# A change to a kernel

A Trainium2 kernel in Tile. Each change is traced through the code before it is run; then its result is given, and at the end why.

## The inputs

From the reference program:

~~~python
D_MODEL = 1024
BATCH = 1
SEQ = 256
DEPTH = 1
PLE_DIM = 256
D_POOL = 512
POOL_WINDOWS = (2, 4, 8, 16)
N_POOL_GROUPS = len(POOL_WINDOWS)
POOL_GROUP = D_POOL // N_POOL_GROUPS
D_ATTN = D_MODEL - D_POOL
N_HEADS = 8
HEAD_DIM = D_ATTN // N_HEADS
MOBA_BLOCK = 256
MOBA_TOPK = 3
Q_CHUNK = 32
NUM_BUCKETS = 32
MAX_DISTANCE = 128
D_FF = 2816
CONV_WIDTH = 3
EPS = 1e-6
D_IN = D_POOL + 3 * D_ATTN
DEPTH_2 = 2
N_MEM = 256
N_MIXERS = 3
HEAD_DIM_2 = 64
MIX_HEADS = 12
MIX_WIDTH = MIX_HEADS * HEAD_DIM_2
XA_HEADS = 4
XA_WIDTH = XA_HEADS * HEAD_DIM_2
OUT_IN = MIX_WIDTH + XA_WIDTH
ROPE_THETA = 500000.0
ROT_DIM = HEAD_DIM_2 // 4
LN_EPS = 1e-5
RMS_EPS = 1e-6
DEEPNORM_ALPHA = (2.0 * DEPTH_2) ** 0.25
DEEPNORM_BETA = (8.0 * DEPTH_2) ** -0.25
NSA_KV_HEADS = 4
NSA_GROUP = MIX_HEADS // NSA_KV_HEADS
NSA_KV_WIDTH = NSA_KV_HEADS * HEAD_DIM_2
CMP_LEN = 32
CMP_STRIDE = 16
CMP_HIDDEN = 128
SEL_BLOCK = 64
SEL_TOPK = 16
WINDOW = 512
NSA_QBLOCK = 32
MLA_Q_RANK = 256
def setup_inputs(seed=0):
    out = dict(first_inputs(seed))
    for name, value in second_inputs(seed + 1).items():
        if name != "x":
            out[name + "_2"] = value
    return out
def setup_inputs(seed=0):
    import zlib
    import numpy as np
    out = dict(_drawn_inputs(seed))
    spreads = {}
    factors = {'conv_b': 3.584,
     'nsa_cmp_pe_2': 6.227,
     'mla_q_norm_2': 8.0,
     'mla_kv_norm_2': 8.0,
     'moe_b_grp_2': 6.314,
     'moe_b_exp_2': 8.0}
    for name, (base, spread) in spreads.items():
        noise = np.random.default_rng([zlib.crc32(name.encode()), seed]).standard_normal(out[name].shape)
        drawn = base * np.exp(spread * noise) if base else spread * noise
        out[name] = __import__('jax').numpy.asarray(drawn.astype(out[name].dtype))
    for name, factor in factors.items():
        out[name] = (out[name] * factor).astype(out[name].dtype)
    return out
~~~

## The kernel

This version passes the check below. Parts that the changes do not touch are left out, as marked.

~~~python
import bisect
import math
from contextlib import ExitStack, contextmanager
import numpy as np
import concourse.bass as bass
import concourse.tile as tile
from concourse import mybir
from concourse.bass import ds
F32 = mybir.dt.float32
F32R = mybir.dt.float32r
BF = mybir.dt.bfloat16
I32 = mybir.dt.int32
# ... lines 13 to 15 left out
S = 256
D = 1024
# ... lines 18 to 20 left out
def _columns(parts):
    at, c = {}, 0
    for name, a in parts:
        at[name] = (c, c + a.shape[1])
        c += a.shape[1]
    return at, np.ascontiguousarray(np.concatenate([a for _, a in parts], 1).astype(np.float32))
# ... lines 27 to 31 left out
def _constants():
    p = np.arange(128)
    causal = np.where(p[None, :] <= p[:, None], 0.0, NEG)
    before = (p[:, None] < p[None, :]).astype(np.float32)
# ... lines 36 to 42 left out
    fn = (np.float32(500000.0) ** (-np.arange(0, 16, 2, dtype=np.float32) / np.float32(16))).astype(np.float32)
    fm = (np.float32(10000.0) ** (-np.arange(0, 32, 2, dtype=np.float32) / np.float32(32))).astype(np.float32)
    for m in range(128):
        j = m % 64
        if j < 16:
            inv_n[m], sgn_n[m], rot_n[m] = fn[j % 8], (-1.0 if j < 8 else 1.0), 1.0
# ... lines 49 to 64 left out
    at, blob = _columns([
# ... lines 66 to 72 left out
    return at, blob, buckets
# ... lines 74 to 76 left out
def _layout(i):
# ... lines 78 to 80 left out
    for l in range(2):
        rb[:20, l] = np.concatenate([f("moe_b_grp_2")[l], f("moe_b_exp_2")[l]])
        w = np.concatenate([f("moe_w_grp_2")[l], f("moe_w_exp_2")[l]], 1)
        rw.append(w.reshape(8, 128, 20).transpose(1, 0, 2).reshape(128, 160))
    pe = f("nsa_cmp_pe_2")[0].reshape(2, 16, 128).transpose(2, 0, 1).reshape(128, 32)
    at, vecs = _columns([
# ... lines 87 to 91 left out
    a = {
        "cblob": CBLOB, "buckets": BUCKETS, "vecs": vecs,
        "x": f("x")[0], "xT": f("x")[0].T, "pT": f("p")[0, 0].T, "memT": f("mem_2")[0].T,
        "positions": f("positions_2").astype(np.int32), "rel_bias": f("rel_bias"),
        "rbrow": rb[:20].T, "rows": np.concatenate([f("g_mix_post"), f("g_ffn_post"), f("ln_g_2").reshape(4, D), f("ln_b_2").reshape(4, D)], 0),
        "w_in": f("w_in")[0], "w_pool": f("w_pool")[0], "w_out": f("w_out")[0], "w_up": f("w_up")[0],
        "w_down": f("w_down")[0], "w_ple": f("w_ple")[0], "w_ple_gate": f("w_ple_gate")[0],
        "nsa_w_in": f("nsa_w_in_2")[0], "cmp_w1": f("nsa_cmp_w1_2")[0], "mla_w_in": f("mla_w_in_2")[0],
        "mla_w_uq": f("mla_w_uq_2")[0], "mla_w_ukv": f("mla_w_ukv_2")[0], "mem_w_kv": f("mem_w_kv_2"),
        "w_out2": f("w_out_2"), "moe_w_gate": f("moe_w_gate_2"), "moe_w_up": f("moe_w_up_2"),
        "moe_w_down": f("moe_w_down_2"),
    }
    return {k: np.ascontiguousarray(v) for k, v in a.items()}, at
class Tile:
    def __init__(self, kind, size, room, dt=F32):
        self.kind, self.size, self.room, self.dt, self.log = kind, size, room, dt, []
# ... lines 108 to 117 stand in the diff
    def __getattr__(self, op):
        return lambda *a, **k: self.plan.record([(self, op, a, k)])
class Plan:
    HOP = 0.2
    SAME = {"DVE": 0.13, "ACT": 0.15, "POOL": 0.06, "PE": 0.0, "SP": 0.0}
# ... lines 123 to 128 stand in the diff
    UNIT = 256
# ... lines 130 to 136 stand in the diff
        self.tensor, self.vector = Engine(self, "PE", nc.tensor), Engine(self, "DVE", nc.vector)
# ... lines 138 to 153 stand in the diff
        self.placed.append(Tile(kind, size, room, dt))
        dims, step = [[size, 128]], size
# ... lines 156 to 170 stand in the diff
                self.spans[key] = self.tc.nc.alloc_sbuf_tensor_at(
                    f"span{len(self.spans)}", [128, t.room * self.UNIT], F32, offset=self.arena_at + t.base * 4)
            whole = self.spans[key]
        n = whole.shape[1]
# ... lines 175 to 181 stand in the diff
        if t is None:
            return None, 0
        if t.size == 0:
            return t, 1
        key = (t.size, offset, tuple(tuple(x) for x in ap.ap))
        if key not in self.cells:
            p0, np_ = offset // t.size, ap.ap[0][1]
            off = np.array([offset % t.size])
            for s, n in ap.ap[1:]:
                off = (off[:, None] + s * np.arange(n if s else 1)[None, :]).ravel()
            row = 0
            for c in np.unique(off * 64 // t.size):
                row |= 1 << int(c)
            bits = 0
            for b in range(p0 // 32, (p0 + np_ - 1) // 32 + 1):
                bits |= row << (64 * b)
# ... lines 198 to 200 left out
    def cost(eng, op, a, k):
        n = a[0].free_size()
        psum = any(isinstance(x, bass.AP) and x.space == bass.MemoryType.PSUM for x in a)
        if op.startswith("dma"):
            return 1.0 if eng == "POOL" else 0.06
        if eng == "PE":
            moving = a[2] if op == "matmul" else a[1]
            passes = 2 if op == "transpose" else 4 if moving.dtype == F32 else 1
            half = a[0].shape[0] <= 64 and n > 128
# ... lines 210 to 212 left out
        held = sum(isinstance(x, bass.AP) and x.free_size() == 1 for x in (a[2:4] if op == "tensor_scalar" else a[2:3]))
        if eng == "ACT":
            held = sum(isinstance(k.get(x), bass.AP) for x in ("scale", "bias"))
            return (0.052 if psum else 0.094) + 0.00083 * n + 0.093 * held + (0.34 if "accum_out" in k else 0.0)
        if eng == "POOL":
            return {"memset": 0.04 + 0.00104 * n, "tensor_copy": 0.12 + 0.0034 * n,
                    "tensor_scalar": 0.33 + 0.00083 * n if held else 0.15 + 0.0034 * n}.get(op, 0.15 + 0.0021 * n)
        fast = op in ("tensor_copy", "tensor_scalar") and not psum
        return 0.069 + (0.061 * held if op in ("tensor_scalar", "scalar_tensor_tensor") else 0.0) + (0.00052 if fast else 0.00104) * n
    def record(self, alts, reads=None, writes=None, name="ALL", cost=2.0, fn=None):
        if fn is None:
            _, op, a, k = alts[0]
            writes = [a[0]] + ([k["accum_out"]] if "accum_out" in k else [])
            reads = [x for x in list(a[1:]) + [v for n, v in k.items() if n != "accum_out"] if isinstance(x, bass.AP)]
        g = self.joint
        if g is None or not g:
            o = Op(len(self.ops), len(self.ops))
            self.ops.append(o)
            if g is not None:
                g.append(o)
            if fn is not None:
                o.alts = [(name, cost, [fn])]
# ... lines 235 to 241 stand in the diff
            o = g[0]
            (e, n, a, k), = alts
            en, c, calls = o.alts[0]
            assert e.name == en
            calls.append((e.real, n, a, k))
            o.alts[0] = (en, c + self.cost(e.name, n, a, k), calls)
        for aps, wr in ((reads, False), (writes, True)):
            for ap in aps:
                t, bits = self.area(ap)
                if t is None:
                    continue
                keep = []
                for p, w, b in t.log:
                    if b & bits and (w or wr) and p is not o:
                        o.deps.add(p)
                    if not (wr and b & ~bits == 0 and p is not o):
                        keep.append((p, w, b))
                if not any(p is o and w == wr and bits & ~b == 0 for p, w, b in keep):
                    keep.append((o, wr, bits))
                t.log = keep
                if t not in o.tiles:
                    o.tiles.append(t)
        return o
    @contextmanager
    def group(self):
        self.joint = []
        yield
        self.joint = None
    @contextmanager
    def filler(self, later=10 ** 6):
        self.later = later
        yield
        self.later = 0
    def either(self, *alts):
        return self.record(list(alts))
    def order(self):
# ... lines 278 to 284 stand in the diff
        version = dict.fromkeys(total, 0)
        kinds = {}
        for o in reversed(ops):
            for d in o.deps:
                d.rank = min(d.rank, o.rank)
        for o in ops:
            o.left = len(o.deps)
            for d in o.deps:
                d.succ.append(o)
            for t in o.tiles:
                if t.first is None:
# ... lines 296 to 302 stand in the diff
        for p, u in use.items():
            assert u.max() <= total[p], (p, int(u.max()), int(u.argmax()))
        engines = ["PE", "DVE", "ACT", "POOL", "SP", "ALL"]
        free = {e: 0.0 for e in engines}
        cand = {e: [] for e in engines}
        front, wire, out, now = 0, 0.0, [], 0.0
        ranks = sorted((o.rank, o.pos) for o in ops)
        lead = 0
        def offer(o):
            for e, _, _ in o.alts:
                bisect.insort(cand[e], (o.rank, o.pos, o))
        for o in ops:
            if o.left == 0:
                offer(o)
        def place(p, r, taken_p, at):
            if p != "arena":
                ok = np.flatnonzero(~taken_p)
                if not len(ok):
                    return None
                i = ok[np.argmin(when[p][ok])]
                return when[p][i], int(i)
            m = len(taken_p) // r
            busy = taken_p[:m * r].reshape(m, r).any(1)
            late = when[p][:m * r].reshape(m, r).max(1)
            ok = np.flatnonzero(~busy)
            if not len(ok):
                return None
            late = np.maximum(late[ok], at)
            keys = [-ok if r < 8 else ok]
            for size in (8, 4, 2):
                if size > r:
                    q = -(-len(taken_p) // size)
                    part = np.append(taken_p, np.ones(q * size - len(taken_p), bool)).reshape(q, size).any(1)
                    keys.append(~part[ok * r // size])
            i = np.lexsort(keys + [late])[0]
            return late[i], int(ok[i]) * r
        def room(o, at):
            new = [t for t in o.tiles if t.kind and not t.live]
            if not new:
                return 0.0, []
            far = o.rank > ranks[lead][0] + self.CLOSE and o.pos > front + self.HEAD
            key = (far, front) + tuple(version[space(t)] for t in new)
            if o.bad == key:
                return None
            need = {}
            for t in new:
                need[space(t)] = need.get(space(t), 0) + t.room
            for t in new:
                p = space(t)
                if t.first > front and (use[p][front:t.first] > total[p] - need[p] - self.MARGIN.get(p, 0)).any():
                    o.bad = key
                    return None
                if far and t.kind in self.FAR:
                    if t.kind in ("ps", "tiny"):
                        full = (~taken[p]).sum() - need[p] < self.FAR[t.kind]
                    else:
                        full = kinds.get(t.kind, 0) >= self.FAR[t.kind]
                    if full:
                        o.bad = key
                        return None
            spots, time = [], 0.0
            marks = {p: taken[p].copy() if len(new) > 1 or far else taken[p] for p in need}
            for t in new:
                p = space(t)
                s = place(p, t.room, marks[p], at)
                if s is None:
                    o.bad = key
# ... lines 370 to 373 left out
                spots.append((t, s[1]))
            if far and "arena" in need:
                left = ~marks["arena"]
                if left.sum() < o.spare or left[:len(left) // 8 * 8].reshape(-1, 8).all(1).sum() < 2:
                    o.bad = key
                    return None
            return time, spots
        def near(o, e):
            return max([t + self.HOP for b in o.tiles if b.kind == "ps" for x, t in b.ends.items() if x != e], default=0.0)
        ticks = {}
        def stream(s, c):
            while c > 1e-9:
                i = int(s / self.TICK + 1e-9)
                rate = 1.0 if ticks.get(i - 1, 0.0) >= 0.375 * self.TICK else 0.5
                use = min((i + 1) * self.TICK - s, c / rate)
# ... lines 389 to 395 stand in the diff
                f = max(free.values()) if e == "ALL" else free[e]
                for _, _, o in cand[e][:self.LOOK]:
                    s = max(f, o.ready)
                    if best is not None and s >= best[0] or low is not None and s > low + self.NEAR:
                        continue
                    r = room(o, s)
                    if r is None:
                        continue
                    s = max(s, r[0], near(o, e))
                    if o.bytes:
                        s = max(s, wire - self.QUEUE)
                    picks.append((s, o.rank, o, r[1]))
                    if low is None or s < low:
                        low = s
                    if s <= f:
                        break
                if not picks:
                    continue
                s, _, o, spots = min((q for q in picks if q[0] <= low + self.NEAR), key=lambda q: q[1])
                if best is None or s < best[0]:
                    best = (s, e, o, spots)
            if best is None:
                print("STUCK front", front, "lead", ranks[lead], "t", max(free.values()), {p: (~v).sum() for p, v in taken.items()}, kinds)
                for e in engines:
                    for _, _, q in cand[e][:6]: print(" ", e, q.rank, q.pos, q.alts[0][2][0][1:2] if not callable(q.alts[0][2][0]) else "fn", q.bad, [(t.kind, t.live, t.room, t.first, t.last) for t in q.tiles if t.kind], [int(use[space(t)][front:t.first].max()) for t in q.tiles if t.kind and not t.live and t.first > front])
# ... lines 421 to 426 stand in the diff
                    free[x] = end
            else:
                free[e] = end
            if o.bytes:
                wire = max(wire, end + 1.3) + o.bytes * 2.778e-6
                end = wire + 0.9
            o.done, o.end = True, end
            for a in o.alts:
                cand[a[0]].remove((o.rank, o.pos, o))
            for t, i in spots:
                p = space(t)
                t.live, t.base = True, i * {"arena": self.UNIT, "tiny": 16, "ps": 0}[p]
                t.at = i
                taken[p][i:i + t.room] = True
                kinds[t.kind] = kinds.get(t.kind, 0) + 1
# ... lines 442 to 444 left out
            for t in o.tiles:
                t.left -= 1
                t.end = max(t.end, end)
                t.ends[e] = end
                if t.left == 0 and t.kind:
                    p = space(t)
                    taken[p][t.at:t.at + t.room] = False
                    when[p][t.at:t.at + t.room] = t.end + self.HOP
                    kinds[t.kind] -= 1
                    use[p][front:t.last + 1] -= t.room
                    version[p] += 1
            while front < n and ops[front].done:
                front += 1
            while lead < n - 1 and ops[ranks[lead][1]].done:
                lead += 1
            for q in o.succ:
                q.left -= 1
                lag = self.SAME.get(e, self.HOP) if all(a[0] == e for a in q.alts) and not o.bytes else self.HOP
                q.ready = max(q.ready, end + lag)
                if q.left == 0:
                    offer(q)
            out.append((s, e, c, o, calls))
        self.out = out
        return out
    def emit(self):
        real = self.real
        for _, _, _, _, calls in self.order():
            for call in calls:
                if callable(call):
                    call()
                else:
                    eng, op, a, k = call
                    getattr(eng, op)(*[real(x) for x in a], **{n: real(x) for n, x in k.items()})
ARENA = 190
TINY = 64
class K:
    def __init__(self, es, tc, A, vat, dbg):
# ... lines 482 to 491 stand in the diff
        return self.nc.tile(shape, dt, "mid")
    def sml(self, shape=(S,), dt=F32):
        return self.nc.tile(list(shape), dt, "sml")
# ... lines 495 to 501 stand in the diff
        return self.nc.stay(self.dram.tile(shape, F32, name=name), 0)
    def hilo(self):
        return self.big([8, S], F32R), self.big([8, S], F32R)
    def load(self, src, shape):
        t = self.big(shape)
        self.nc.sync.dma_start(t, src)
        return t
    def chunk(self, w, r0, nr, c0, ncol):
        return self.load(w[r0:r0 + nr, c0:c0 + ncol].rearrange("(k p) f -> p k f", p=128), [nr // 128, ncol])
    def c(self, name):
        a, b = CAT[name]
        return self.cst[:, a:b]
    def v(self, name, i=None, n=1):
        a, b = self.vat[name]
        return self.vecs[:, a:b] if i is None else self.vecs[:, a + i:a + i + n]
# ... lines 517 to 519 left out
    def row_bcast(self, row):
        t = self.nc.tile([D], F32, "row")
        r = self.A["rows"][row:row + 1, :]
        self.nc.sync.dma_start(t, bass.AP(tensor=r.tensor, offset=r.offset, ap=[[0, 128], [1, D]]))
# ... lines 524 to 547 left out
    def split(self, src, shape):
        t = self.nc.tile([2] + shape, F32R, "fill" if self.nc.later >= 10 ** 6 else "ws")
# ... lines 550 to 556 left out
    def rsqrt(self, v):
        nc = self.nc
        i, t, a = self.tiny(1, I32), self.tiny(), self.tiny()
# ... lines 560 to 562 left out
        for _ in range(3):
            r = self.tiny()
# ... lines 565 to 568 left out
    def rms_r(self, s0, s1, r2=None):
        nc = self.nc
        m = self.tiny()
        if s1 is not None:
            nc.vector.tensor_add(m, s0, s1)
            s0 = m
        if r2 is not None:
# ... lines 576 to 579 left out
        if r2 is not None:
            q = self.tiny()
# ... lines 582 to 599 left out
    def feat_tile(self, w, h, evac):
        p = self.ps()[:, :S]
        for kk in range(2):
            wv = self.split(w[:, 4 * kk:4 * kk + 4], [4] + list(w.shape[2:]))
# ... lines 604 to 608 left out
    def tok256(self, w, c0, h, evac):
        wc = self.chunk(w, 0, D, c0, 256)
        ps = [self.ps()[:, :256] for _ in range(2)]
# ... lines 612 to 626 left out
    def tok512(self, w, c0, h, ks=range(8), late=False):
        Y = [self.ps(), self.ps()]
        wait = []
        for n, k in enumerate(ks):
# ... lines 631 to 634 left out
            if late and n >= 4:
                wait.append((k, wv))
# ... lines 637 to 642 left out
    def trans(self, x, t, n, h, gain=None):
# ... lines 644 to 651 left out
        if gain is None:
# ... lines 653 to 658 left out
    def attend(self, score, spans, scale, coef=None, bias=None):
# ... lines 660 to 663 left out
        for qt in range(2):
            nk, Pq = spans[qt], P[qt]
            nm, sm = self.tiny(2), self.tiny(2)
            sv = score(qt)
            if bias is not None:
# ... lines 669 to 678 left out
            if coef is not None:
# ... lines 680 to 695 left out
    def pv_causal(self, o, vs, pt, start=True, stop=True):
        mm = self.nc.tensor.matmul
        for s in range(2):
            mm(o[64 * s:64 * s + 64, :S], vs[s][:, 0], pt[s][:, 0:2], start=start, stop=False)
        for s in range(2):
            mm(o[64 * s:64 * s + 64, 128:S], vs[s][:, 1], pt[s][:, 2], start=False, stop=stop)
    def halves(self, s):
        return slice(64 * s, 64 * s + 64)
    def setup(self):
        nc, A = self.nc, self.A
        n = A["vecs"].shape[1]
        self.vecs = self.stay([128, n], "vecs")
        nc.sync.dma_start(self.vecs[:, :16], A["vecs"][:, :16])
        self.cst = self.stay([128, CBLOB.shape[1]], "cst")
        self.ident = self.c("ident")
        self.ones = self.stay([128, 128], "ones")
# ... lines 712 to 717 stand in the diff
        nc.sync.dma_start(self.vecs[:, 16:], A["vecs"][:, 16:])
        r = A["rbrow"]
        nc.sync.dma_start(self.rb, bass.AP(tensor=r.tensor, offset=r.offset, ap=[[0, 128], [20, 2], [1, 20]]))
        nc.gpsimd.memset(self.ones, 1.0)
        for t, s in ((self.identb, self.ident), (self.causalb, self.c("causal")), (self.befb, self.c("before")), (self.onesb, self.ones)):
            nc.vector.tensor_copy(t, s)
    def routers(self):
        nc = self.nc
        rw = self.v("rw").rearrange("p (l k n) -> p l k n", l=2, k=8)
        for l in range(2):
            p = self.ps()
            with nc.group():
                for k in range(8):
                    nc.tensor.matmul(p[:, :20], self.v("ln_b", 16 * l + k).to_broadcast([128, 128]), rw[:, l, k], start=(k == 0), stop=(k == 7))
            nc.vector.tensor_add(self.rb[:, l], self.rb[:, l], p[:, :20])
            nc.vector.tensor_mul(rw[:, l], rw[:, l], self.v("ln_g", 16 * l, 8).unsqueeze(2).to_broadcast([128, 8, 20]))
    def relative_bias(self):
# ... lines 735 to 747 left out
        nc.sync.dma_start(rev, bass.AP(tensor=scr.tensor, offset=scr.offset, ap=[[1, 128], [384, 8], [1, S]]))
# ... lines 749 to 768 left out
    def pool_mix(self, g, u, mixT):
        nc = self.nc
        w_ = 2 << g
        cur, width = u[:, g], 1
        while width < w_:
# ... lines 774 to 778 left out
        nc.vector.tensor_mul(cur[:, :w_ - 1], cur[:, :w_ - 1], self.cst[:, f:f + w_ - 1])
        pl = self.sml()
        nc.vector.scalar_tensor_tensor(pl, cur, 1.0 / w_, u[:, g], op0=OP.mult, op1=OP.subtract)
# ... lines 782 to 786 left out
    def block1(self):
# ... lines 788 to 790 left out
        xT, w0 = self.big([8, S]), self.big([8, 256])
        xTs = A["xT"].rearrange("(k p) t -> p k t", p=128)
        w0s = W[:, 512:768].rearrange("(k p) f -> p k f", p=128)
        for a in range(0, 8, 2):
            nc.sync.dma_start(xT[:, a:a + 2], xTs[:, a:a + 2])
# ... lines 796 to 799 left out
        for k in range(8):
            g = self.v("g_mix_pre", k)
            self.scaled(h[0][:, k], xT[:, k], g)
            nc.vector.scalar_tensor_tensor(h[1][:, k], xT[:, k], g, h[0][:, k], op0=OP.mult, op1=OP.subtract)
# ... lines 804 to 809 left out
        for t in range(2):
            ss, dump = self.tiny(), self.mid([D])
            nc.scalar.activation(dump, x[:, t], AF.Square, accum_out=ss)
            r_tok.append(self.rms_r(ss, None))
# ... lines 814 to 857 left out
        for t in range(2):
            ss, dump = [self.tiny() for _ in range(4)], self.mid([512])
# ... lines 860 to 871 left out
            r2s.append(r2)
# ... lines 873 to 875 left out
    def mlp(self, x, h, r2s, R2):
# ... lines 877 to 881 left out
        def down(c, a):
            wd = self.chunk(A["w_down"], 256 * c, 256, 0, D)
            last = []
            for j in range(2):
                for n in range(2):
                    wv = self.split(wd[:, j, n * 512:n * 512 + 512], [512])
                    if c == 10:
                        last.append((j, n, wv))
# ... lines 890 to 894 left out
        before = None
        for c in range(11):
            a = self.mid([2, 2, S], F32R)
            ge = []
            def gate(j, p):
# ... lines 900 to 906 left out
                ge.append(cv)
# ... lines 908 to 912 left out
            if before is not None:
# ... lines 914 to 929 left out
        for t in range(2):
            ss, dump = [self.tiny() for _ in range(2)], self.mid([512])
# ... lines 932 to 952 left out
    def rope_tables(self):
# ... lines 954 to 958 left out
        nc.sync.dma_start(pi, bass.AP(tensor=p.tensor, offset=p.offset, ap=[[0, 128], [1, S]]))
        nc.vector.tensor_copy(pf, pi)
        half_pi = self.tiny()
# ... lines 962 to 982 left out
        rot, nrot = self.c("rot_n"), self.tiny()
# ... lines 984 to 1024 left out
    def compressed(self, W, h):
        nc, A = self.nc, self.A
        blk, w1 = [], []
        for i, c0 in ((0, 768), (1, 1024)):
# ... lines 1029 to 1039 left out
            blk.append(bt)
            w1.append(self.chunk(A["cmp_w1"][i], 0, 2048, 0, 128))
# ... lines 1042 to 1080 left out
    def compressed_probs(self, c, q, kcz, gates, PcT):
        nc = self.nc
        for qt in range(2):
# ... lines 1084 to 1088 left out
            sc, mx, sm = self.sml([6, 16]), self.tiny(6), self.tiny(6)
            bc = lambda n: self.c(n)[:, qt * 16:qt * 16 + 16].unsqueeze(1).to_broadcast([128, 6, 16])
            over = lambda a: a.unsqueeze(2).to_broadcast([128, 6, 16])
            nc.vector.tensor_add(sc, p[:, :96].rearrange("p (h n) -> p h n", h=6), bc("cmpneg"))
            nc.vector.tensor_reduce(mx, sc, axis=AX.X, op=OP.max)
            nc.vector.tensor_sub(sc, sc, over(mx))
# ... lines 1095 to 1100 left out
            nc.vector.tensor_mul(sc, sc, over(sm))
# ... lines 1102 to 1104 left out
    def nsa(self, x):
# ... lines 1106 to 1126 left out
        with nc.filler(self.LATE):
# ... lines 1128 to 1130 left out
            q.append(self.queries(1, W, h))
# ... lines 1132 to 1155 left out
    def nsa_pair(self, j, c, q, kall, gates, PcT, vb, vs, mixT):
        nc = self.nc
        PTs, heads = [], []
        for s in range(2):
            hd = 2 * j + s
            i = hd - 6 * c
            kv = hd // 3
            heads.append((i, kv))
# ... lines 1164 to 1172 left out
            PTs.append(self.attend(score, (128, 256), 0.125, coef=lambda qt: gates[:, qt, hd, 1:3]))
        o = self.ps()
        with nc.group():
            for s, (i, kv) in enumerate(heads):
                nc.tensor.matmul(o[64 * s:64 * s + 64, :S], vb[:96, c, i], PcT[:96], start=True, stop=False)
            for b in range(2):
                self.pv_causal(o, [vs[:, b, :, kv * 64:kv * 64 + 64] for _, kv in heads], [PTs[s][:, b] for s in range(2)],
# ... lines 1180 to 1194 left out
    def moments(self, xs, eps):
        nc = self.nc
        st, mv, ve, nm = self.tiny(12), self.tiny(2), self.tiny(), self.tiny()
# ... lines 1198 to 1201 left out
        r = self.rsqrt(ve)
        nc.vector.tensor_scalar(nm, mv[:, 0:1], r, -1.0, op0=OP.mult, op1=OP.mult)
        return mv[:, 0:1], r, nm
    def ln_gained(self, i, F, done):
        nc, x = self.nc, self.x
        g, b = self.row_bcast(2 + i), self.row_bcast(6 + i)
        m = [self.moments(F[t], 1e-5 / ALPHA ** 2) for t in range(2)]
        for n in range(2):
            ns = slice(n * 512, n * 512 + 512)
            for t in range(2):
                (mean, r, nm), xs = m[t], x[:, t, ns]
                if n == 0:
                    nc.vector.scalar_tensor_tensor(xs, F[t][n], mean, g[:, ns], op0=OP.subtract, op1=OP.mult)
                    nc.vector.scalar_tensor_tensor(xs, xs, r, b[:, ns], op0=OP.mult, op1=OP.add)
                else:
                    nc.scalar.activation(xs, F[t][n], AF.Identity, scale=r, bias=nm)
# ... lines 1218 to 1224 stand in the diff
        for t in range(2):
            for n in range(2):
                ns = slice(n * 512, n * 512 + 512)
                self.tt(x[:, t, ns], x[:, t, ns], g[:, ns], OP.mult)
                self.tt(x[:, t, ns], x[:, t, ns], b[:, ns], OP.add)
    def moe(self, l):
        nc, A, x = self.nc, self.A, self.x
        nc.spare = self.MOE_SPARE
        gi = (l * 2) * 8
        lng = lambda k: self.v("ln_g", gi + k)
        lnb = lambda k: self.v("ln_b", gi + k)
        xT, xh, xl = self.big([8, S]), self.big([2, D], F32R), self.big([2, D], F32R)
        rw = self.v("rw")[:, 160 * l:160 * l + 160].rearrange("p (k n) -> p k n", k=8)
        pl = self.ps()
        for t in range(2):
            ts_ = slice(t * 128, t * 128 + 128)
            for n in range(2):
# ... lines 1242 to 1246 left out
                self.copy(xT[:, 4 * n:4 * n + 4, ts_], p.rearrange("p (k q) -> p k q", k=4))
                with nc.group():
                    for k in range(4 * n, 4 * n + 4):
                        nc.tensor.matmul(pl[:, t * 20:t * 20 + 20], xT[:, k, ts_], rw[:, k], start=(k == 0), stop=(k == 7))
# ... lines 1251 to 1266 left out
        gsel, sel = self.tiny(8), self.sml([8, 4])
# ... lines 1268 to 1270 left out
        selb = self.stay([128, 2, 16], "selb%d" % l, BF)
# ... lines 1272 to 1279 left out
        pos = self.sml([2, 16])
        nc.vector.scalar_tensor_tensor(pos, p[:, :32].rearrange("p (t e) -> p t e", t=2), 1.0, sel, op0=OP.add, op1=OP.mult)
        nc.vector.tensor_scalar(pos, pos, -1.0, None, op0=OP.add)
# ... lines 1283 to 1291 left out
        w, gate, s2 = self.sml([2, 16]), self.sml([2, 16]), self.tiny(4).rearrange("p (a t) -> p a t", a=2)
# ... lines 1293 to 1302 left out
        cnt, over = self.tiny(), self.tiny(1, I32)
        nc.vector.tensor_reduce(cnt, p[:, 32:48], axis=AX.X, op=OP.max)
        nc.vector.tensor_scalar(over, cnt, float(CAP), None, op0=OP.is_gt)
        slots = self.c("slots").unsqueeze(1).to_broadcast([128, 4, CAP])
        F = [[self.ps() for _ in range(2)] for _ in range(2)]
        for pr in range(8):
            h = pr % 2
            if h == 0:
                Sq, xq = self.sml([2, 256], F32R), self.mid([8, 256])
                for t in range(2):
                    nc.vector.tensor_tensor(Sq[:, t].rearrange("p (e c) -> p e c", e=4), slots,
                                            pos[:, t, 2 * pr:2 * pr + 4].unsqueeze(2).to_broadcast([128, 4, CAP]), op=OP.is_equal)
# ... lines 1315 to 1334 left out
            ST, gw = self.sml([S], F32R), self.tiny()
# ... lines 1336 to 1340 left out
            for w_ in ("moe_w_gate", "moe_w_up"):
                p = self.ps()
                for c in range(2):
                    ws_ = [self.chunk(A[w_][l, 2 * pr + e], 512 * c, 512, 0, 512) for e in range(2)]
# ... lines 1345 to 1351 left out
                gu.append(p)
            hd, hT = self.nc.tile([512], F32, "mid"), self.nc.tile([4, 128], F32, "mid")
            nc.scalar.activation(hd, gu[0], AF.Silu)
            nc.vector.scalar_tensor_tensor(hd, hd, gw, gu[1], op0=OP.mult, op1=OP.mult)
            p = self.ps()
            with nc.group():
                for k in range(4):
                    nc.tensor.transpose(p[:, k * 128:k * 128 + 128], hd[:, k * 128:k * 128 + 128], self.ident)
            self.copy(hT, p.rearrange("p (k c) -> p k c", k=4))
            yp = [self.ps() for _ in range(2)]
            for c in range(2):
                wd = [self.chunk(A["moe_w_down"][l, 2 * pr + e], 256 * c, 256, 0, D) for e in range(2)]
                for kk in range(2):
                    k = 2 * c + kk
                    with nc.group():
                        for n in range(2):
                            for e in range(2):
                                nc.tensor.matmul(yp[n][self.halves(e)], hT[:, k, self.halves(e)],
                                                 wd[e][:, kk, n * 512:n * 512 + 512], start=(k == 0), stop=(k == 3))
            yh, yl = self.mid([2, 512], F32R), self.mid([2, 512], F32R)
            for n in range(2):
                self.put_split(yp[n], yh[:, n], yl[:, n])
            for t in range(2):
                st = ST[:, t * 128:t * 128 + 128]
                with nc.group():
# ... lines 1377 to 1382 stand in the diff
                self.overflow(l, xT, gate, pos, over)
            if pr == 2:
# ... lines 1385 to 1391 stand in the diff
        nc, tc = plan.nc, self.tc
        og = self.sml([16, 2])
# ... lines 1394 to 1403 stand in the diff
                    nc.vector.tensor_scalar(xT_[:, k], xT_[:, k], self.v("ln_g", 16 * l + k), self.v("ln_b", 16 * l + k), op0=OP.mult, op1=OP.add)
                with tc.For_i(0, 16) as e:
                    nc.vector.tensor_copy(oge_, og_[:, ds(e, 1)].rearrange("p e t -> p (e t)"))
                    for i, w in enumerate(("moe_w_gate", "moe_w_up")):
                        for k in range(8):
                            nc.gpsimd.dma_start(w_[k % 2], A[w][l].rearrange("e d f -> (e d) f")[ds(e * D + k * 128, 128), :])
                            for t in range(2):
                                nc.tensor.matmul(ps[2 * i + t], xT_[:, k, t * 128:t * 128 + 128], w_[k % 2], start=(k == 0), stop=(k == 7))
                    for t in range(2):
                        nc.scalar.activation(hd_[:, t], ps[t], AF.Silu)
                        nc.vector.scalar_tensor_tensor(hd_[:, t], hd_[:, t], oge_[:, t:t + 1], ps[2 + t], op0=OP.mult, op1=OP.mult)
                    for t in range(2):
                        for k in range(4):
                            nc.tensor.transpose(ps[t][:, k * 128:k * 128 + 128], hd_[:, t, k * 128:k * 128 + 128], self.ident)
                        nc.vector.tensor_copy(hT_[:, 4 * t:4 * t + 4], ps[t].rearrange("p (k c) -> p k c", k=4))
                    for n in range(2):
                        ns = slice(n * 512, n * 512 + 512)
                        for k in range(4):
                            nc.gpsimd.dma_start(w_[k % 2], A["moe_w_down"][l].rearrange("e f d -> (e f) d")[ds(e * 512 + k * 128, 128), ns])
                            for t in range(2):
# ... lines 1424 to 1430 stand in the diff
            ns = slice(n * 512, n * 512 + 512)
            self.nc.sync.dma_start(out[t * 128:t * 128 + 128, ns], x[:, t, ns])
        self.ln_gained(3, F, done)
    def mla(self, F):
        nc, A, x = self.nc, self.A, self.x
        h = self.hilo()
        self.ln_gained(1, F, lambda t, n: self.trans(x, t, n, h))
        W = A["mla_w_in"]
        cT, cL = self.mid([3, S], F32R), self.mid([3, S], F32R)
        sq = self.mid([3, S])
        def lat(i, p, gain):
            nc.scalar.activation(sq[:, i], p, AF.Square)
            self.scaled(cT[:, i], p, gain)
            nc.vector.scalar_tensor_tensor(cL[:, i], p, gain, cT[:, i], op0=OP.mult, op1=OP.subtract)
        wkv = [self.chunk(W, 512 * r, 512, 256, 160) for r in range(2)]
# ... lines 1446 to 1469 left out
        kall = [self.mid([4, S]) for _ in range(3)]
# ... lines 1471 to 1477 left out
        def factor(tiles, dim):
            p, r = self.ps(), self.sml()
            with nc.group():
                for i in tiles:
                    nc.tensor.matmul(p[:, :S], self.ones, sq[:, i], start=(i == tiles[0]), stop=(i == tiles[-1]))
# ... lines 1483 to 1487 left out
        r_kv, p = self.tiny(2), self.ps()
# ... lines 1489 to 1493 left out
        v = [self.mid([2, 6, 64]) for _ in range(2)]
        for hb in range(2):
            wv = self.split(wu[:, 0, 6 * hb:6 * hb + 6], [6, 64])
            for i in range(3):
# ... lines 1498 to 1501 left out
                hd = 6 * hb + 2 * i
                nc.vector.tensor_mul(kall[hd // 4][:64, hd % 4:hd % 4 + 2], p[:64].rearrange("p (s q) -> p s q", s=2),
# ... lines 1504 to 1515 left out
        def queries(hb):
# ... lines 1517 to 1531 left out
            q.append(qt)
# ... lines 1533 to 1559 left out
def body(tc, A, out, vat, dbg=None, stage=9):
    with ExitStack() as es:
# ... lines 1562 to 1573 left out
        elif stage == 3:
# ... lines 1575 to 1579 left out
        k.nc.emit()
def kernel(**inputs):
# ... lines 1582 to 1586 left out
    A = {k: nc.dram_tensor(f"in_{k}_dram", v.shape, mybir.dt.from_np(v.dtype), kind="ExternalInput").ap()
         for k, v in lay.items()}
    out = nc.dram_tensor("out_0_dram", (S, D), F32, kind="ExternalOutput").ap()
# ... lines 1590 to 1593 left out
~~~

## The check

Each version is built for the chip and then run in the instruction-level simulator with its race detector on. The run must end, and the outputs must be finite and agree with the reference within bounds. A version can fail by a data race, a semaphore race, a deadlock, NaN or inf, wrong values, a read of memory that it has not written, or a refusal by the build. The simulator fills memory that was never written with NaN and refuses most reads of bytes that still belong to an earlier tile. Tile gives a tile its slot at its first write; tiles of one tag take their slots in the order in which the code first writes them, while other ready work may be reordered; a deadlock over slots is found when the kernel is built.

## Change 1, to the kernel above

~~~diff
--- before.py
+++ after.py
@@ -108,10 +108,10 @@
         self.first = self.last = self.base = None
         self.left, self.end, self.live, self.ends = 0, 0.0, False, {}
 class Op:
-    __slots__ = ("alts", "pos", "rank", "deps", "succ", "left", "ready", "tiles", "done", "end", "bad", "bytes", "spare")
+    __slots__ = ("alts", "pos", "rank", "deps", "succ", "left", "ready", "tiles", "done", "end", "bad", "bytes", "spare", "warm")
     def __init__(self, pos, rank):
         self.pos, self.rank, self.alts, self.deps, self.succ, self.tiles = pos, rank, [], set(), [], []
-        self.left, self.ready, self.done, self.end, self.bad, self.bytes = 0, 0.0, False, 0.0, None, 0
+        self.left, self.ready, self.done, self.end, self.bad, self.bytes, self.warm = 0, 0.0, False, 0.0, None, 0, False
 class Engine:
     def __init__(self, plan, name, real):
         self.plan, self.name, self.real = plan, name, real
@@ -123,6 +123,7 @@
     NEAR = 0.05
     LOOK = 80
     QUEUE = 3.0
+    GAP = 0.6
     TICK = 10.24 / 3
     CLOSE = 60
     HEAD = 10
@@ -130,7 +131,7 @@
     SPARE = 28
     MARGIN = {"arena": 8}
     FAR = {"ps": 2, "ws": 5, "row": 0, "tiny": 12}
-    def __init__(self, tc, arena, tiny):
+    def __init__(self, tc, arena, tiny, banks):
         nc = tc.nc
         self.arena_at, self.spans = nc.sbuf_base - arena.shape[1] * 4, {}
         self.tc, self.nc, self.arena, self.tiny = tc, nc, arena, tiny
@@ -138,16 +139,15 @@
         self.scalar, self.gpsimd = Engine(self, "ACT", nc.scalar), Engine(self, "POOL", nc.gpsimd)
         self.sync = Engine(self, "SP", nc.sync)
         self.ops, self.named, self.placed, self.joint, self.cells, self.later, self.spare = [], {}, [], None, {}, 0, self.SPARE
-        self.units, self.tinies, self.banks = arena.shape[1] // self.UNIT, tiny.shape[1] // 16, 8
+        self.warm, self.idle = True, None
+        self.units, self.tinies, self.banks = arena.shape[1] // self.UNIT, tiny.shape[1] // 16, banks
+        self.virtual = {arena.tensor.name, tiny.tensor.name, banks[0].tensor.name}
     def stay(self, t, size=None):
         self.named[t.tensor.name] = Tile(None, int(np.prod(t.shape[1:])) if size is None else size, 0)
         return t
-    def bank(self, t):
-        self.named[t.tensor.name] = Tile("ps", 512, 1)
-        return t
     def tile(self, shape, dt, kind):
         size = int(np.prod(shape))
-        if kind == "tiny":
+        if kind in ("tiny", "ps"):
             room = 1
         else:
             room = next(r for r in (1, 2, 4, 8) if r * self.UNIT >= size)
@@ -156,15 +156,18 @@
         for n in shape:
             step //= n
             dims.append([step, n])
-        ap = bass.AP(tensor=(self.tiny if kind == "tiny" else self.arena).tensor, offset=len(self.placed) << 24, ap=dims)
+        whole = {"tiny": self.tiny, "ps": self.banks[0]}.get(kind, self.arena)
+        ap = bass.AP(tensor=whole.tensor, offset=len(self.placed) << 24, ap=dims)
         return ap if dt == F32 else ap.bitcast(dt)
     def real(self, x):
-        if not isinstance(x, bass.AP) or x.tensor.name not in (self.arena.tensor.name, self.tiny.tensor.name):
+        if not isinstance(x, bass.AP) or x.tensor.name not in self.virtual:
             return x
         t = self.placed[(x.offset >> 24) - 1]
         row, at = divmod(x.offset & (1 << 24) - 1, t.size)
         if t.kind == "tiny":
             whole, at = self.tiny.tensor, at + t.base
+        elif t.kind == "ps":
+            whole = self.banks[t.at].tensor
         else:
             key = (t.base, t.room, t.dt)
             if key not in self.spans:
@@ -175,7 +178,7 @@
         ap = bass.AP(tensor=whole, offset=row * n + at, ap=[[n, x.ap[0][1]]] + [list(d) for d in x.ap[1:]])
         return ap if x.dtype == F32 else ap.bitcast(x.dtype)
     def area(self, ap):
-        if ap.offset >> 24:
+        if ap.tensor.name in self.virtual:
             t, offset = self.placed[(ap.offset >> 24) - 1], ap.offset & (1 << 24) - 1
         else:
             t, offset = self.named.get(ap.tensor.name), ap.offset
@@ -235,7 +238,7 @@
             else:
                 o.alts = [(e.name, self.cost(e.name, n, a, k), [(e.real, n, a, k)]) for e, n, a, k in alts]
                 o.rank += self.later
-                o.spare = self.spare
+                o.spare, o.warm = self.spare, self.warm
                 if alts[0][1].startswith("dma"):
                     o.bytes, o.rank = a[0].size() * 4, o.pos
         else:
@@ -278,7 +281,7 @@
         ops = self.ops
         n = len(ops)
         space = lambda t: t.kind if t.kind in ("ps", "tiny") else "arena"
-        total = {"ps": self.banks, "tiny": self.tinies, "arena": self.units}
+        total = {"ps": len(self.banks), "tiny": self.tinies, "arena": self.units}
         use = {p: np.zeros(n + 1, np.int32) for p in total}
         when = {p: np.zeros(c) for p, c in total.items()}
         taken = {p: np.zeros(c, bool) for p, c in total.items()}
@@ -296,7 +299,7 @@
                     t.first = o.pos
                 t.last = o.pos
                 t.left += 1
-        for t in self.placed + [t for t in self.named.values() if t.kind]:
+        for t in self.placed:
             if t.first is not None:
                 use[space(t)][t.first:t.last + 1] += t.room
         self.peak = {p: int(u.max()) for p, u in use.items()}
@@ -389,7 +392,7 @@
                 ticks[i] = ticks.get(i, 0.0) + use * rate
                 s, c = s + use, c - use * rate
             return s
-        while len(out) < n:
+        for _ in range(n):
             best = None
             for e in engines:
                 picks, low = [], None
@@ -421,6 +424,15 @@
             assert best is not None, "nothing can go on"
             s, e, o, spots = best
             _, c, calls = next(a for a in o.alts if a[0] == e)
+            if e == "PE" and o.warm and self.idle is not None and s - free[e] > self.GAP:
+                at = free[e]
+                rest = np.flatnonzero(~taken["ps"] & (when["ps"] <= at))
+                while len(rest):
+                    i = int(at / self.TICK + 1e-9)
+                    if at + (0.22 if ticks.get(i - 1, 0.0) >= 0.375 * self.TICK else 0.44) > s - 0.1:
+                        break
+                    out.append((at, e, 0.215, Op(o.pos, o.rank), [self.idle(rest[0])]))
+                    at = stream(at, 0.215) + 0.003
             end = stream(s, c) if e == "PE" else s + c
             if e == "ALL":
                 for x in engines:
@@ -482,10 +494,10 @@
         self.es, self.tc, self.A, self.vat, self.dbg = es, tc, A, vat, dbg
         pool = lambda n, b, **k: es.enter_context(tc.tile_pool(name=n, bufs=b, **k))
         self.keep, self.dram = pool("keep", 1), pool("dram", 1, space=bass.MemoryType.DRAM)
-        self.psum = pool("ps", 8, space=bass.MemoryType.PSUM)
+        psum = pool("ps", 1, space=bass.MemoryType.PSUM)
         tiny = self.keep.tile([128, TINY * 16], F32, name="tiny")
         arena = tc.nc.alloc_sbuf_tensor("arena", [128, ARENA * Plan.UNIT], F32).ap()
-        self.nc = Plan(tc, arena, tiny)
+        self.nc = Plan(tc, arena, tiny, [psum.tile([128, 512], F32, name="ps%d" % i) for i in range(8)])
     def big(self, shape, dt=F32):
         return self.nc.tile(shape, dt, "big")
     def mid(self, shape, dt=F32):
@@ -495,7 +507,7 @@
     def tiny(self, n=1, dt=F32):
         return self.nc.tile([16], dt, "tiny")[:, :n]
     def ps(self):
-        return self.nc.bank(self.psum.tile([128, 512], F32, name="ps", tag="ps"))
+        return self.nc.tile([512], F32, "ps")
     def stay(self, shape, name, dt=F32):
         return self.nc.stay(self.keep.tile(shape, dt, name=name))
     def scratch(self, shape, name):
@@ -712,6 +724,11 @@
         self.bfs = self.stay([128, 4, 128], "bfs", BF)
         self.identb, self.causalb, self.befb, self.onesb = (self.bfs[:, i] for i in range(4))
         self.rb = self.stay([128, 2, 20], "rb")
+        busy = self.keep.tile([128, 512], BF, name="busy")
+        nc.nc.gpsimd.memset(busy, 0.0)
+        def idle(bank):
+            return lambda: nc.nc.tensor.matmul(nc.banks[bank], busy[:, :128], busy, start=True, stop=True)
+        nc.idle = idle
     def setup2(self):
         nc, A = self.nc, self.A
         nc.sync.dma_start(self.cst, A["cblob"])
@@ -1218,7 +1235,7 @@
                     nc.vector.tensor_mul(xs, xs, g[:, ns])
                     self.tt(xs, xs, b[:, ns], OP.add)
                 done(t, n)
-    MOE_SPARE = 12
+    MOE_SPARE = 28
     def gained(self, i):
         x = self.x
         g, b = self.row_bcast(2 + i), self.row_bcast(6 + i)
@@ -1377,6 +1394,7 @@
                     for n in range(2):
                         nc.tensor.matmul(F[t][n], st, yh[:, n], start=(pr == 0), stop=False)
                         nc.tensor.matmul(F[t][n], st, yl[:, n], start=False, stop=(pr == 7))
+            nc.warm = False
             if pr == 0:
                 self.gained(2 * l)
             if pr == 1:
@@ -1385,7 +1403,7 @@
                 for t in range(2):
                     for n in range(2):
                         nc.tensor.matmul(F[t][n], self.ident, x[:, t, n * 512:n * 512 + 512], start=False, stop=False)
-        nc.spare = nc.SPARE
+        nc.spare, nc.warm = nc.SPARE, True
         return F
     def overflow(self, l, xT, gate, pos, over):
         plan, A, x = self.nc, self.A, self.x
@@ -1394,10 +1412,10 @@
         plan.vector.scalar_tensor_tensor(og.rearrange("p e t -> p t e"), pos, CAP - 0.5, gate, op0=OP.is_gt, op1=OP.mult)
         oge, hd, hT = self.tiny(2), self.mid([2, 512]), self.mid([8, 128])
         wt = [self.sml([512]) for _ in range(2)]
-        ps = [self.ps() for _ in range(4)]
+        banks = [self.ps() for _ in range(4)]
         def emit():
             xT_, og_, x_, oge_, hd_, hT_ = (plan.real(a) for a in (xT, og, x, oge, hd, hT))
-            w_ = [plan.real(a) for a in wt]
+            w_, ps = [plan.real(a) for a in wt], [plan.real(a) for a in banks]
             rv = nc.values_load(plan.real(over)[0:1, 0:1], min_val=0, max_val=1)
             with tc.If(rv > 0):
                 for k in range(8):
@@ -1424,7 +1442,7 @@
                                 nc.tensor.matmul(ps[2 + t], hT_[:, 4 * t + k], w_[k % 2], start=(k == 0), stop=(k == 3))
                         for t in range(2):
                             nc.vector.scalar_tensor_tensor(x_[:, t, ns], ps[2 + t], 1.0, x_[:, t, ns], op0=OP.mult, op1=OP.add)
-        plan.record(None, [xT, og, over, x], [x, xT, oge, hd, hT] + wt + ps, fn=emit)
+        plan.record(None, [xT, og, over, x], [x, xT, oge, hd, hT] + wt + banks, fn=emit)
     def finish(self, F, out):
         x = self.x
         def done(t, n):
~~~

### Trace

1. Hunks in the diff's order.
- `Op` gains the slot `warm`.
- `GAP = 0.6` is added.
- `Plan.__init__` takes `banks`.
- `self.banks` becomes a list; `warm`, `idle` and `virtual` are new; `bank()` is removed; kind "ps" gets `room = 1`.
- `tile` builds a virtual PSUM pattern on `banks[0]`; `real` maps it to `banks[t.at]`.
- `area` tests the tensor name, not the offset.
- `record` copies `warm`.
- `total["ps"] = len(self.banks)`; `use` counts only `placed`.
- `while len(out) < n` becomes `for _ in range(n)`.
- Filler matmuls are inserted in PE gaps, into bank `rest[0]`.
- Pool "ps": `bufs` 8 becomes 1, with eight tiles ps0..ps7.
- `ps()` returns a virtual tile.
- `setup` adds `busy` [128,512] bf16, a GpSimd memset and `idle`.
- `MOE_SPARE` 12 becomes 28.
- `nc.warm` is False after the first pair in `moe` and True at its end.
- `overflow` maps its four banks through `real` and records `banks`.

2. Pool: do eight tiles fit with one buffer? Each has its own name, ps0..ps7. If the name gives the tag, as with "tiny" in the one-buffer pool `keep`, each gets one slot. 512 × 4 B = 2 KiB is one bank, and 8 banks is the total the Trainium skill, "PSUM — Partial Sum Buffer", gives. The old shared tag with 8 buffers took the same space. The fit is exact.

3. Address mapping. `tile([512], F32, "ps")` gives size 512 and `dims = [[512,128],[1,512]]`, offset `len(self.placed) << 24`. The slice `p[64:128, :S]` adds 64 × 512 = 32768. In `real`, `divmod(32768, 512)` gives row 64, at 0; `n = whole.shape[1]` = 512; the offset is 64 × 512 in `banks[t.at]`. `t.at = i` is set at placement, and `emit` runs after `order()` has returned. The inner offsets, all below 128 × 512 = 65536, stay under 2^24. The partition step remains one row. The same form already carries `tiny`, a pool tile viewed through a raw `bass.AP`.

4. `area`: are unshifted patterns on a virtual name ever recorded? All three names come only through `tile` in the printed lines. `idle` and the body of `emit` call `nc.nc` or the real `nc` and bypass `record`. `overflow` now passes the virtual `banks`, so `area` finds their `Tile` objects. Lines 1242 to 1246 and similar use `self.ps()` results unseen.

5. Bank reuse. Before, each `ps()` was a fresh Tile tile and Tile ordered slot reuse. Now the Plan owns it: `taken[p][i:i + t.room] = True` at the first touch, and `taken[p][t.at:...] = False` when `t.left == 0`, that is, after the last operation on the tile is appended to `out`. A new owner is therefore emitted after every access of the old owner. Tile tracks RAW, WAR and WAW per tile from the emitted order, so the new owner's first matmul waits on the old readers of `ps%d`. The removed release waits are replaced by these. Reordering of ready work cannot cross a tracked dependency.

6. Several new PSUM tiles in one operation, as in `overflow` with four: `marks = {p: taken[p].copy() if len(new) > 1 ...}`. The line that marks a chosen spot lies in lines 370 to 373, left out. In `moe`, `F` holds 4 banks while `overflow` takes 4 at `pr == 1`: 8 of 8. The `assert u.max() <= total[p]` counts the same tiles as before, now from `placed`, with the same total of 8.

7. Filler: can it overwrite a live bank? `rest = np.flatnonzero(~taken["ps"] & (when["ps"] <= at))` is computed before `o`'s spots are marked. Three cases follow.
- The bank is free and stays free: the filler writes zeros that nobody reads.
- The bank is the one `o` is about to take: the fillers are appended before `o`, so `o` writes after them on PE. The Trainium skill, "TensorE: Matmul & The Clock Gate", states that matmuls start and finish in program order.
- The bank belongs to a tile with an open group, such as `F[t][n]` or `pl`: `taken` is True, so it is excluded.
A bank freed by a DVE or ACT reader already in `out` gets a WAR wait from Tile, whatever the model's clock says.

8. Late binding: `self.idle(rest[0])` calls `idle(bank)`, whose lambda closes over its own parameter. `nc.banks[bank]` is a list indexed by a NumPy integer, which is legal. `emit` handles it through `callable(call)`. The loop now counts scheduled operations, n trips, so the fillers in `out` do not end it early.

9. Written-bits. A filler with `start=True` clears and sets the bits of the whole bank on all four quadrants. Does a later group rely on clear bits? Printed first matmuls start their groups, for example with `start=(k == 0)`, `start=True` or `start=(pr == 0)`. In `nsa_pair`, head s starts partitions 64s..64s+63 with `start=True`. In `moe`, `pl[:, t*20:...]` starts at `k == 0` for t = 0 and again for t = 1; the second start clears bits only, after t = 0 has finished, provided both chains keep their order on the shared tile. `area` cells are 8 columns wide; columns 0..19 cover cells 0..2 and 20..39 cover cells 2..4, so cell 2 links them. A rotated slot had an arbitrary bit state before as well, so no printed group depends on it.

10. `busy`: who writes it first? `nc.nc.gpsimd.memset(busy, 0.0)` is traced during `setup`, before `k.nc.emit()`, and covers all 128 × 512 elements. Tile orders it ahead of every filler read. GpSimd writes SBUF here, which is legal. Operands: `lhsT` [128,128] bf16, `rhs` [128,512] bf16, output [128,512] fp32, one bank. Result is zero, finite.

11. SBUF: `busy` adds 1024 B per partition. The arena is 190 × 256 × 4 = 194560 B and `tiny` 4096 B, 198656 B together; `bfs` 1024 B and `ones` 512 B are known; `vecs` and `cst` widths are unseen. Against about 208 KiB (212992 B), 12.8 KiB remain for those, and the total cannot be formed. This stays a residual risk of refusal.

12. `MOE_SPARE = 28`: in `room`, `left.sum() < o.spare` refuses only when `far` holds, meaning rank beyond `lead + CLOSE` and position beyond `front + HEAD`. The operation at `front` is never far, so progress remains. The stricter value changes order only.

13. Conditional block: `ps` inside `tc.If` is now four persistent tiles, also used outside. Fillers are emitted wholly before or after the `emit` call, never inside. `Op.warm` stays False for the `fn` operation, whose engine is "ALL". `x_`, `xT_` already cross this boundary with the same tracking.

14. Forecast. No printed line yields a certain fault. The riskiest new access is the filler's write to a whole PSUM bank; `~taken["ps"]` keeps it off live tiles and Tile's tracking on `ps0..ps7` orders it after earlier readers. Lesser risks are the unsummed SBUF total and unseen uses of PSUM patterns. The version is expected to pass.

Verdict before the run: it passes the check (chance of passing: 77 in 100).

### Result

The version passed the check.

## Why change 1 passed

A near version produced NaN or inf:

~~~text
output 0 (1, 256, 1024): relative error nan (under 2e-2 is asked for); farthest at (0, 0, 0): nan for -1.2820744514465332; 262144 of 262144 elements are not finite
~~~

From that version to this one:

~~~diff
--- before.py
+++ after.py
@@ -393,5 +393,5 @@
                 s, c = s + use, c - use * rate
             return s
-        while len(out) < n:
+        for _ in range(n):
             best = None
             for e in engines:
~~~

The weakest point is the scheduler's trip count in `order()`. In the kernel before the change, `while len(out) < n` was exact, because each trip appended one entry, `out.append((s, e, c, o, calls))`, for one of the `n` recorded operations. The change adds a second append for the filler matmuls, `[self.idle(rest[0])]`, which are not among the `n`. The rule comes from the code: the loop must run once per recorded operation, and `for _ in range(n)` does so however many fillers enter `out`.

The near version keeps `while len(out) < n`. Each filler counts as an operation, so the loop stops that many operations early, and `emit` traces only what is in `out`. The tail of the schedule is never emitted. The message reports 262144 of 262144 elements not finite, which is all of 256 × 1024. It does not name the dropped operations. An operation is offered only when `q.left == 0`, so an emitted store follows all its producers and writes finite values; with no finite element, the dropped tail includes the four stores `dma_start(out[t * 128:t * 128 + 128, ns], x[:, t, ns])`, so that the output keeps the simulator's NaN fill.

The fillers themselves stay off live PSUM tiles through `~taken["ps"]`, and they read `busy` after its memset. Behaviour on a chip: not run.

The trace in hindsight. Step 8 decided it: "The loop now counts scheduled operations, n trips". Step 14 ranked the filler's PSUM write as riskiest and omitted this line.

Step 11 is false in "12.8 KiB remain": about 212,800 − 198656 − 1024 (`bfs`) − 512 (`ones`) − 1024 (`busy`) leaves about 11,600 B.

Step 5 misplaces the release of a bank: `taken[p][t.at:t.at + t.room] = False` runs before `out.append((s, e, c, o, calls))` in the same trip, not after it; its conclusion holds, because a new owner is placed only in a later trip.

Step 2 guessed that each name gives its own tag. Steps 4 and 6 rested on left-out lines, and step 11 on the unseen widths of `vecs` and `cst`. The pass settles these for the build and the simulator: eight banks were placed, `busy` fitted, and the four banks of `overflow` found room beside `F`.

To carry over. When a change appends extra entries to a scheduler's output list, check every loop bound that uses the length of that list as the count of work done; an early exit drops the last operations, the output stores among them.
